# A change to a kernel

A Trainium2 kernel in Tile. Each change is traced through the code before it is run; then its result is given, and at the end why.

## The inputs

From the reference program:

~~~python
D_MODEL = 1024
BATCH = 1
SEQ = 1024
DEPTH = 2
CHUNK = 64
SB_BLOCK = 128
EPS = 1e-6
GLA_HEADS = 4
GLA_HEAD_K = 64
GLA_HEAD_V = 128
GLA_DK = GLA_HEADS * GLA_HEAD_K
GLA_DV = GLA_HEADS * GLA_HEAD_V
GLA_GATE_RANK = 16
GLA_GATE_NORMALIZER = 16.0
SB_HEADS = 8
SB_HEAD_DIM = 64
SB_D = SB_HEADS * SB_HEAD_DIM
MIX_WIDTH = GLA_DV + SB_D
IN_WIDTH = 2 * GLA_DK + 2 * GLA_DV + GLA_GATE_RANK + 3 * SB_D
CONV_WIDTH = 31
D_FF = -(-8 * D_MODEL // (3 * 256)) * 256
N_EVEN = (DEPTH + 1) // 2
N_ODD = DEPTH // 2
kernel_name = "hybrid_gla_stickbreaking_conformer_trunk"
_drawn_inputs = setup_inputs
def setup_inputs(seed: int = 0) -> dict:
    key = jax.random.key(seed)
    ks = iter(jax.random.split(key, 32))
    def nrm(shape, scale):
        return jax.random.normal(next(ks), shape, jnp.float32) * scale
    def gain(shape):
        return 1.0 + nrm(shape, 0.05)
    return {
        "x": nrm((BATCH, SEQ, D_MODEL), 1.0),
        "mix_norm": gain((DEPTH, D_MODEL)),
        "ffn_norm": gain((DEPTH, D_MODEL)),
        "hy_w_in": nrm((N_EVEN, D_MODEL, IN_WIDTH), D_MODEL ** -0.5),
        "hy_w_gate2": nrm((N_EVEN, GLA_GATE_RANK, GLA_DK), GLA_GATE_RANK ** -0.5),
        "hy_b_gate": nrm((N_EVEN, GLA_DK), 0.1),
        "hy_gla_norm": gain((N_EVEN, GLA_HEAD_V)),
        "hy_sb_q_norm": gain((N_EVEN, SB_HEAD_DIM)),
        "hy_sb_k_norm": gain((N_EVEN, SB_HEAD_DIM)),
        "hy_w_out": nrm((N_EVEN, MIX_WIDTH, D_MODEL), MIX_WIDTH ** -0.5),
        "cv_w_pw1": nrm((N_ODD, D_MODEL, 2 * D_MODEL), D_MODEL ** -0.5),
        "cv_b_pw1": nrm((N_ODD, 2 * D_MODEL), 0.02),
        "cv_w_dw": nrm((N_ODD, CONV_WIDTH, D_MODEL), CONV_WIDTH ** -0.5),
        "cv_b_dw": nrm((N_ODD, D_MODEL), 0.02),
        "cv_ln_g": gain((N_ODD, D_MODEL)),
        "cv_ln_b": nrm((N_ODD, D_MODEL), 0.02),
        "cv_w_pw2": nrm((N_ODD, D_MODEL, D_MODEL), D_MODEL ** -0.5),
        "cv_b_pw2": nrm((N_ODD, D_MODEL), 0.02),
        "ffn_w_gate": nrm((DEPTH, D_MODEL, D_FF), D_MODEL ** -0.5),
        "ffn_w_up": nrm((DEPTH, D_MODEL, D_FF), D_MODEL ** -0.5),
        "ffn_w_down": nrm((DEPTH, D_FF, D_MODEL), D_FF ** -0.5),
    }
def setup_inputs(seed=0):
    import zlib
    import numpy as np
    out = dict(_drawn_inputs(seed))
    spreads = {}
    factors = {'hy_b_gate': 2.747,
     'hy_sb_q_norm': 5.062,
     'hy_sb_k_norm': 5.589,
     'cv_b_pw1': 5.86,
     'cv_b_dw': 3.184,
     'cv_ln_b': 6.247,
     'cv_b_pw2': 3.855,
     'hy_gla_norm': 2.747,
     'cv_ln_g': 2.872}
    for name, (base, spread) in spreads.items():
        noise = np.random.default_rng([zlib.crc32(name.encode()), seed]).standard_normal(out[name].shape)
        drawn = base * np.exp(spread * noise) if base else spread * noise
        out[name] = __import__('jax').numpy.asarray(drawn.astype(out[name].dtype))
    for name, factor in factors.items():
        out[name] = (out[name] * factor).astype(out[name].dtype)
    return out
~~~

## The kernel

This version passes the check below. Parts that the changes do not touch are left out, as marked.

~~~python
from contextlib import ExitStack
import concourse.bass as bass
import concourse.tile as tile
from concourse import mybir
from concourse.masks import make_identity
from concourse._compat import with_exitstack
F32 = mybir.dt.float32
F32R = mybir.dt.float32r
I32 = mybir.dt.int32
BF16 = mybir.dt.bfloat16
AF = mybir.ActivationFunctionType
ALU = mybir.AluOpType
DVE = mybir.EngineType.DVE
PSUM = bass.MemoryType.PSUM
DRAM = bass.MemoryType.DRAM
P = 128
D = 1024
T = 1024
NK = D // P
NT = T // P
# ... lines 21 to 27 stand in the diff
LN_EXP_SET = 6
SIGMOID_SET = 2
BACC = dict(dynamic_dma_scratch_size=1024)
def r32(ap):
    return ap.bitcast(F32)
@with_exitstack
def trunk(ctx, tc, x, mix_norm, ffn_norm, hy_w_in, hy_w_gate2, hy_b_gate, hy_gla_norm,
          hy_sb_q_norm, hy_sb_k_norm, hy_w_out, cv_w_pw1, cv_b_pw1, cv_w_dw, cv_b_dw,
          cv_ln_g, cv_ln_b, cv_w_pw2, cv_b_pw2, ffn_w_gate, ffn_w_up, ffn_w_down, out):
# ... lines 37 to 39 left out
    const = ctx.enter_context(tc.tile_pool(name="const", bufs=1))
    hold = ctx.enter_context(tc.tile_pool(name="hold", bufs=1))
    dram = ctx.enter_context(tc.tile_pool(name="dram", bufs=1, space=DRAM))
    ident = const.tile([P, P], F32, name="ident")
    make_identity(nc, ident)
# ... lines 45 to 65 left out
    mixg = [va[:, 8 * l:8 * l + 8] for l in range(2)]
    gq, gk, g_gla, b_gate = va[:, 16:17], va[:, 17:18], va[:, 18:19], va[:, 19:21]
    ffng = [vb[:, 8 * l:8 * l + 8] for l in range(2)]
    b_pw1, b_dw, ln_g, ln_b = vb[:, 16:32], vb[:, 32:40], vb[:, 40:48], vb[:, 48:56]
    def split(hi, lo, src, scale=None, eng=None):
        if scale is None:
            nc.scalar.copy(hi, src)
            (eng or nc.vector).tensor_sub(lo, src, r32(hi))
        else:
            nc.scalar.mul(hi, src, scale)
            nc.vector.scalar_tensor_tensor(lo, src, scale, r32(hi), op0=ALU.mult, op1=ALU.subtract)
    small = ctx.enter_context(tc.tile_pool(name="small", bufs=2))
    weights_es = ctx.enter_context(ExitStack())
    raw_p = weights_es.enter_context(tc.tile_pool(name="raw", bufs=2))
    ws_p = weights_es.enter_context(tc.tile_pool(name="ws", bufs=8))
# ... lines 81 to 88 left out
        for _ in range(3):
# ... lines 90 to 94 left out
    def h_tile(name):
        return hold.tile([P, NK, TH], F32R, name=name, tag="h", bufs=4)
    ACT2, BOTH = [nc.scalar.mul] * 2, [nc.scalar.mul, nc.vector.tensor_scalar_mul]
    def norm_stats(xt, junk, name):
        ss = small.tile([P, 8], F32, name=f"ss_{name}", tag="ss")
        s4 = small.tile([P, 4], F32, name=f"s4_{name}", tag="s4")
        rs = small.tile([P, 4], F32, name=f"rs_{name}", tag="rs")
        for i in range(4):
            for j in range(2):
                nc.scalar.activation(junk[i][j], xt[i][:, 512 * j:512 * j + 512], AF.Square,
                                     accum_out=ss[:, 4 * j + i:4 * j + i + 1])
        nc.vector.tensor_add(s4, ss[:, 0:4], ss[:, 4:8])
        inv_sqrt(rs, s4, 1.0 / D, name)
        return rs
# ... lines 109 to 113 left out
        hi, lo = h_tile(f"hh_{name}"), h_tile(f"hl_{name}")
# ... lines 115 to 120 left out
    def load_cols(w, c0, name, n=256):
        raw = raw_p.tile([P, NK, n], F32, name=f"raw_{name}", tag="raw")
        nc.sync.dma_start(raw, w[:, c0:c0 + n].rearrange("(k p) c -> p k c", p=P))
        return raw
    def load_rows(w, r0, n, j, name):
        raw = raw_p.tile([P, n, 512], F32, name=f"raw_{name}", tag="raw")
        nc.sync.dma_start(raw, w[r0:r0 + P * n, 512 * j:512 * j + 512].rearrange("(k p) c -> p k c", p=P))
        return raw
    def parts(raw_ap, name, shape=(P, NK, P)):
        hi = ws_p.tile(list(shape), F32R, name=f"wh_{name}", tag="ws")
        lo = ws_p.tile(list(shape), F32R, name=f"wl_{name}", tag="ws")
        split(hi, lo, raw_ap, eng=weight_engine[0])
        return hi, lo
    weight_engine = [nc.vector]
    def interleave(main, filler):
        res, done = [], 0
        for i, step in enumerate(main):
            res.append(step)
            n = (len(filler) * (i + 1)) // len(main)
            res += filler[done:n]
            done = n
        return res
    marks = []
    def run(steps):
        ready = [s for s in steps if isinstance(s, tuple)]
        got = {}
        def fetch():
            if ready:
                s = ready.pop(0)
                got[id(s)] = s[0]()
        fetch()
        for s in steps:
            if isinstance(s, tuple):
                w = got.pop(id(s))
                fetch()
                s[1](w)
                marks.append(next(i for i in reversed(nc.cur_bb.bb.instructions) if i.engine == DVE))
            else:
                s()
    def mm3(ps, sh, sl, mh, ml, first, last, **kw):
        nc.tensor.matmul(ps, sh, mh, start=first, stop=False, **kw)
        nc.tensor.matmul(ps, sh, ml, start=False, stop=False, **kw)
        nc.tensor.matmul(ps, sl, mh, start=False, stop=last, **kw)
    def down(w, r0, acts, xt, tiles, ps, tag, j, name):
        n = len(acts)
        def weights():
            raw = load_rows(w, r0, n, j, f"{name}{j}")
            wts = []
            for q in range(0, n, 2):
                m = min(2, n - q)
                hi, lo = parts(raw[:, q:q + m, :], f"{name}{j}{q}", (P, m, 512))
                wts += [(hi[:, e, :], lo[:, e, :]) for e in range(m)]
            return wts
        def body(wts):
            cs = slice(512 * j, 512 * j + 512)
            for i in tiles:
                po = ps.tile([P, 512], F32, name=f"po_{i}_{j}", tag=tag)
                for q in range(n):
                    ah, al = acts[q]()(i)
                    mm3(po, ah, al, *wts[q], q == 0, q == n - 1)
                nc.vector.tensor_add(xt[i][:, cs], xt[i][:, cs], po)
# ... lines 182 to 206 stand in the diff
                            mm3(pm, w[0][:, k, :], w[1][:, k, :], hT()[0][:, k, :], hT()[1][:, k, :],
                                k == 0, k == k0 + 3, skip_group_check=True)
# ... lines 209 to 215 stand in the diff
                prod = pr[1]
            else:
                sigmoid(s, pr[0])
                nc.vector.tensor_mul(s, s, pr[0])
                prod = s
            nc.vector.tensor_mul(prod, s, pr[1])
# ... lines 222 to 237 stand in the diff
                          mybir.DependencyInfo(mybir.DependencyClass.NoSync, mybir.DependencyReason.DATA),
                          reason="activation tables")
    table, users = [], []
    def load_set(set_id):
        ld = nc.scalar.add_instruction(mybir.InstLoadActFuncSet(
            name=nc.get_next_instruction_name(), engine=mybir.EngineType.Activation, act_func_set_id=set_id,
            ins=[], outs=[])).ins
        for i in users + table:
            behind(ld, i)
        users.clear()
        table[:] = [ld]
    def act_in_set(*a, **k):
        i = nc.scalar.activation(*a, **k).ins
        for ld in table:
            behind(i, ld)
        users.append(i)
# ... lines 254 to 256 left out
    dr = lambda name, shape: dram.tile(shape, F32, name=name)
    sr_d = dr("sr_d", [4, P, T])
    gq_d = dr("gq_d", [P, 2, T])
    ke_d = dr("ke_d", [P, 2, T])
    gv_d = dr("gv_d", [T, 512])
    q_d = dr("q_d", [4, P, T])
# ... lines 263 to 269 stand in the diff
            t = x_tile(f"xr{i}")[:, 0:D]
            nc.sync.dma_start(t, xin[i * P:(i + 1) * P, :])
            xres[i] = t
    def out_project(h, ps, ft):
        oT = []
        def load(g):
            if not oT:
                oT.extend((h_tile(f"oTh{h}"), h_tile(f"oTl{h}")))
            for c in range(4 * g, 4 * g + 4):
                o = ft(f"ot{c}{h}")
                nc.sync.dma_start(o, o_d[c, :, TH * h:TH * h + TH])
                split(oT[0][:, c, :], oT[1][:, c, :], o)
        res = []
        for g in (1, 0):
            acts = [lambda c=c: lambda i: (oT[0][:, c, sub(i)], oT[1][:, c, sub(i)]) for c in range(4 * g, 4 * g + 4)]
            res.append(lambda g=g: load(g))
            res += [down(hy_w_out[0], 512 * g, acts, xres, range(4 * h, 4 * h + 4), ps, "b", j, f"wo{g}{h}")
                    for j in range(2)]
        return res
    with ExitStack() as es:
        ftp = es.enter_context(tc.tile_pool(name="ft1", bufs=5))
        tp = es.enter_context(tc.tile_pool(name="t1", bufs=8))
        bcp = es.enter_context(tc.tile_pool(name="bc1", bufs=6))
        wtp = es.enter_context(tc.tile_pool(name="wt1", bufs=2))
        gp = es.enter_context(tc.tile_pool(name="g1", bufs=1))
        psp = es.enter_context(tc.tile_pool(name="ps1", bufs=1, space=PSUM))
        class Ps:
            BUFS = {"a": 2, "b": 2, "zw": 3, "o": 1}
            def tile(self, shape, dt, name, tag):
                return psp.tile(shape, dt, name=name, tag=tag, bufs=self.BUFS[tag])
        ps = Ps()
        psum = lambda tag, name: ps.tile([P, 512], F32, name, tag)
        ft = lambda name: ftp.tile([P, 512], F32, name=name, tag="ft")
# ... lines 303 to 334 left out
        hT = []
# ... lines 336 to 341 left out
            def weights():
                raw = load_cols(w_in, c0, f"{name}{h}")
                return [parts(raw[:, :, P * c:P * c + P], f"{name}{h}{c}") for c in range(2)]
            def body(ws):
                for c, w in enumerate(ws):
                    pm = psum("a", f"pm_{name}_{c}{h}")
                    for k in range(NK):
                        mm3(pm, w[0][:, k, :], w[1][:, k, :], hT[h][0][:, k, :], hT[h][1][:, k, :],
                            k == 0, k == NK - 1)
                    consume(c, pm)
# ... lines 352 to 410 left out
            def weights():
                raw = load_cols(w_in, 512 + 256 * c, f"gv{c}{h}")
                return [parts(raw[:, 4 * kk:4 * kk + 4, :], f"gv{c}{h}{kk}", (P, 4, 256)) for kk in range(2)]
            def body(ws):
                for i in range(4 * h, 4 * h + 4):
                    pm = psum("a", f"pm_gv{c}{i}")[:, 0:256]
                    hh, hl = hT[i // 4]
                    for k in range(NK):
                        wh, wl = ws[k // 4]
                        mm3(pm, hh[:, k, sub(i)], hl[:, k, sub(i)], wh[:, k % 4, :], wl[:, k % 4, :],
                            k == 0, k == NK - 1)
                    vt = ft(f"gv_{c}{i}")[:, 0:256]
                    nc.scalar.copy(vt, pm)
                    nc.sync.dma_start(gv_d[P * i:P * i + P, 256 * c:256 * c + 256], vt)
# ... lines 425 to 596 left out
        def gla_tile(i):
# ... lines 598 to 618 left out
            for n in range(2):
                pu = psum(gt[n], f"pu{i}{n}")
                rw = slice(64 * n, 64 * n + 64)
                for c in range(2):
                    cs = slice(256 * c, 256 * c + 256)
                    ks = slice(P * c, P * c + P)
# ... lines 625 to 632 left out
            on = gp.tile([P, 512], F32, name=f"on{i}", tag="on", bufs=4)
            gla_o[i] = on
            for c in range(2):
                po = psum(gt[2], f"pgo{i}{c}")
# ... lines 637 to 644 left out
        def gla_out(i):
            on = gla_o[i]
            tk = slice(P * i, P * i + P)
            ss = gp.tile([P, 4], F32, name=f"gss{i}", tag="gss", bufs=2)
# ... lines 649 to 652 left out
            rs = gp.tile([P, 4], F32, name=f"grs{i}", tag="grs", bufs=2)
            inv_sqrt(rs, ss, 1.0 / P, f"g{i}")
            nc.vector.tensor_mul(on.rearrange("p (h v) -> p h v", h=4), on.rearrange("p (h v) -> p h v", h=4),
                                 rs.unsqueeze(2).to_broadcast([P, 4, P]))
            sr = t_tile(f"ssr{i}")
            nc.sync.dma_start(sr.rearrange("p (c t) -> p c t", c=4), sr_d[:, :, tk].rearrange("c p t -> p c t"))
            pt = psum("zw", f"pot{i}")
            for hd in range(4):
                nc.tensor.transpose(pt[:, P * hd:P * hd + P], on[:, P * hd:P * hd + P], ident)
            nc.vector.scalar_tensor_tensor(sr, pt, g_gla, sr, op0=ALU.mult, op1=ALU.mult)
# ... lines 663 to 669 left out
        def ffn_in():
            xn = [x_tile(f"xn_f0{i}") for i in range(4)]
            xn = [[t[:, 0:512], t[:, 512:D]] for t in xn]
            hf.extend(norm_half(xres[0:4], xn, norm_stats(xres[0:4], xn, "f00"), ffng[0], ps, ["b"], "f00",
                                BOTH))
        hf = []
        act = lambda name: x_tile(name, F32R)[:, 0:T]
        def first(f):
            def run_first():
                with tc.high_priority(2000):
                    f()
            return run_first
# ... lines 682 to 688 stand in the diff
        lx0, lxa = (lambda: load_x(0)), (lambda: xa.append(load_xa(1)))
        norm1 = lambda: input_norm(1, input_stats(1))
        q, k, v, gv, r = [[[f(p2, h) for h in range(2)] for p2 in range(2)]
                          for f in (sb_q, lambda p2, h: sb_k(p2, h), sb_v, gla_v, gate_r)]
# ... lines 693 to 698 left out
        first_mul = list(last_mul)
        run([q[0][0], lxa, load_columns, k[0][0], norm1, q[1][0], k[1][0], (gate_weights, gla_gate), v[0][0],
             use_sigmoid] + a0[:2] + [v[1][0]] + a0[2:4] + [gkk[0]] + a0[4:6] + [gqq[0]] + a0[6:8] + [gv[0][0]]
            + a0[8:10] + [gv[1][0]] + g0[:1] + a0[10:12] + [r[0][0]] + g0[1:2] + a0[12:14] + [r[1][0]] + g0[2:3]
# ... lines 703 to 722 stand in the diff
        u_pairs = lambda name: [[u_tile(f"{name}{i}{j}")[:, 0:512] for j in range(2)] for i in range(4)]
        def norm(h, gcol, name):
# ... lines 725 to 732 stand in the diff
            nc.sync.dma_start(wr[0:TAPS, :], cv_w_dw[0, :, 512 * hh:512 * hh + 512])
            pw = ps.tile([P, 512], F32, name=f"pwd{hh}", tag="n")
            for k in range(4):
                nc.tensor.transpose(pw[:, 32 * k:32 * k + TAPS], wr[0:TAPS, P * k:P * k + P], ident[0:TAPS, 0:TAPS])
            nc.vector.tensor_copy(wd[:, 4 * hh:4 * hh + 4, 0:TAPS],
                                  pw[:, 0:P].rearrange("p (k j) -> p k j", j=32)[:, :, 0:TAPS])
        halo = cp.tile([P, NK, TAPS - 1], F32, name="halo")
        us = {}
        def pw1_steps(h, hT):
            raws = {}
            def weights(c):
                if c % 2 == 0:
                    for t in range(2):
                        raws[t] = load_cols(cv_w_pw1[0], D * t + P * c, f"p{c}{t}{h}")
                return [parts(raws[t][:, :, P * (c % 2):P * (c % 2) + P], f"p{c}{t}{h}") for t in range(2)]
            def chunk(c, ws):
                u = u_tile(f"u{c}{h}")
# ... lines 750 to 755 left out
                for t, w in enumerate(ws):
                    pm = ps.tile([P, 512], F32, name=f"pp{c}{h}{t}", tag="a")
                    for k in range(NK):
                        mm3(pm, w[0][:, k, :], w[1][:, k, :], hT()[0][:, k, :], hT()[1][:, k, :], k == 0, k == NK - 1)
                    pr.append(pm)
                sg = ft(f"sg{c}{h}")
                nc.scalar.activation(sg, pr[1], AF.Sigmoid, bias=b_pw1[:, NK + c:NK + c + 1])
                nc.vector.scalar_tensor_tensor(u[:, TAPS - 1:], pr[0], b_pw1[:, c:c + 1], sg,
                                               op0=ALU.add, op1=ALU.mult)
                if h == 0:
                    nc.gpsimd.tensor_copy(halo[:, c, :], u[:, TH:TH + TAPS - 1])
            return [(lambda c=c: weights(c), lambda ws, c=c: chunk(c, ws)) for c in range(NK)]
        cT, sums = {}, {}
        def conv_steps(h, chunks, on_pool=()):
            def piece(c, j0, j1):
                u = us[h, c]
                if j0 == 0:
                    cT[h, c] = cvp.tile([P, TH], F32, name=f"cv{h}{c}", tag="cv")
                    sums[h, c] = cT[h, c] if c in on_pool else ps.tile([P, TH], F32, name=f"cs{h}{c}", tag="cv")
                acc = sums[h, c]
                for j in range(j0, j1):
                    tap, w = u[:, j:j + TH], wd[:, c, j:j + 1]
# ... lines 778 to 781 left out
                            m = cvp.tile([P, TH], F32, name=f"tap{h}{c}{j}", tag="tap", bufs=2)
# ... lines 783 to 793 left out
        def layer_norm(h, res):
            xn = {}
            def stats(i):
# ... lines 797 to 800 left out
                mv, rs, nb = lv[:, 0:2], lv[:, 2:3], lv[:, 3:4]
                pl = []
                for j in range(2):
                    pt = ps.tile([P, 512], F32, name=f"plt{h}{i}{j}", tag="n")
                    for k in range(4):
                        nc.tensor.transpose(pt[:, sub(k)], cT[h, 4 * j + k][:, sub(i)], ident)
                    nc.vector.bn_stats(bst[:, j, :], pt)
                    pl.append(pt)
                nc.vector.bn_aggr(mv, bst)
                inv_sqrt(rs, mv[:, 1:2], 1.0, f"l{h}{i}")
                nc.vector.scalar_tensor_tensor(nb, mv[:, 0:1], -1.0, rs, op0=ALU.mult, op1=ALU.mult)
                for j in range(2):
                    nc.scalar.activation(xn[i][j], pl[j], AF.Identity, scale=rs, bias=nb)
            def swish(k):
                if k == 0:
                    res.extend((h_tile(f"sh{h}"), h_tile(f"sl{h}")))
                pt = ps.tile([P, 512], F32, name=f"pls{h}{k}", tag="n")
                for i in range(4):
                    nc.tensor.transpose(pt[:, sub(i)], xn[i][k // 4][:, sub(k)], ident)
                s = ft(f"ls{h}{k}")
                nc.scalar.activation(s, pt, AF.Silu, scale=ln_g[:, k:k + 1], bias=ln_b[:, k:k + 1])
                split(res[0][:, k, :], res[1][:, k, :], s)
            return [lambda i=i: stats(i) for i in range(4)] + [lambda k=k: swish(k) for k in range(NK)]
        def pw2(h, sT):
            res = []
            for g in range(2):
                acts = [lambda k=k: lambda i: (sT[0][:, k, sub(i)], sT[1][:, k, sub(i)])
                        for k in range(4 * g, 4 * g + 4)]
                res += [down(cv_w_pw2[0], 512 * g, acts, xres, range(4 * h, 4 * h + 4), ps, "b", j, f"q{g}{h}")
                        for j in range(2)]
            return res
        def add_bias(h):
            bb = act(f"bb{h}").bitcast(F32)
# ... lines 834 to 1002 stand in the diff
_INS = ['x', 'mix_norm', 'ffn_norm', 'hy_w_in', 'hy_w_gate2', 'hy_b_gate', 'hy_gla_norm', 'hy_sb_q_norm',
        'hy_sb_k_norm', 'hy_w_out', 'cv_w_pw1', 'cv_b_pw1', 'cv_w_dw', 'cv_b_dw', 'cv_ln_g', 'cv_ln_b',
        'cv_w_pw2', 'cv_b_pw2', 'ffn_w_gate', 'ffn_w_up', 'ffn_w_down']
def kernel(**inputs):
# ... lines 1007 to 1011 left out
    for name in _INS:
        a = _np.ascontiguousarray(inputs[name])
        arrays[f"in_{name}_dram"] = a
        args.append(nc.dram_tensor(f"in_{name}_dram", a.shape, mybir.dt.from_np(a.dtype), kind="ExternalInput").ap())
    args.append(nc.dram_tensor("out_0_dram", (1, T, D), F32, kind="ExternalOutput").ap())
# ... lines 1017 to 1020 left out
~~~

## The check

Each version is built for the chip and then run in the instruction-level simulator with its race detector on. The run must end, and the outputs must be finite and agree with the reference within bounds. A version can fail by a data race, a semaphore race, a deadlock, NaN or inf, wrong values, a read of memory that it has not written, or a refusal by the build. The simulator fills memory that was never written with NaN and refuses most reads of bytes that still belong to an earlier tile. Tile gives a tile its slot at its first write; tiles of one tag take their slots in the order in which the code first writes them, while other ready work may be reordered; a deadlock over slots is found when the kernel is built.

## Change 1, to the kernel above

~~~diff
--- before.py
+++ after.py
@@ -21,7 +21,7 @@
 TH = T // 2
 DFF = 2816
 NF = DFF // P
-NP = NF // 2
+NPS = (7, NF // 2)
 EPS = 1e-6
 TAPS = 31
 MASKED = -1e30
@@ -182,25 +182,27 @@
         return weights, body
     def sub(i):
         return slice(P * (i % 4), P * (i % 4) + P)
-    def ffn_steps(l, h, hT, xt, ps, ft, act, use_silu, group, last=NF, early=None):
+    def ffn_steps(l, h, hT, xt, ps, ft, act, use_silu, groups, keep=None):
         raws, acts = {}, {}
+        joint = [f for g in groups for f in g[0:len(g) - 1:2]]
         def weights(f):
-            if f % 2 == 0:
-                n = P * min(2, last - f)
-                raws["g"] = load_cols(ffn_w_gate[l], P * f, f"g{l}{f}{h}", n)
-                raws["u"] = load_cols(ffn_w_up[l], P * f, f"u{l}{f}{h}", n)
-            c0 = P * (f % 2)
-            return [parts(raws[t][:, :, c0:c0 + P], f"{t}{l}_{f}_{h}") for t in ("g", "u")]
+            if f not in raws:
+                n = 2 if f in joint else 1
+                pair = {t: load_cols(w[l], P * f, f"{t}{l}{f}{h}", n * P) for t, w in (("g", ffn_w_gate), ("u", ffn_w_up))}
+                for c in range(n):
+                    raws[f + c] = {t: pair[t][:, :, P * c:P * c + P] for t in pair}
+            return [parts(raws[f][t], f"{t}{l}_{f}_{h}") for t in ("g", "u")]
         def chunk(f, ws):
             nm = f"{l}_{f}_{h}"
+            kept = keep is not None and f < NPS[l]
             pr = []
             for t, w in zip(("g", "u"), ws):
                 pr.append(ps.tile([P, 512], F32, name=f"p{t}{nm}", tag="a"))
-                if early is None:
+                if not kept:
                     for k in range(NK):
                         mm3(pr[-1], w[0][:, k, :], w[1][:, k, :], hT()[0][:, k, :], hT()[1][:, k, :],
                             k == 0, k == NK - 1)
-            if early is not None:
+            if kept:
                 for k0 in (0, 4):
                     for t, (pm, w) in enumerate(zip(pr, ws)):
                         for k in range(k0, k0 + 4):
@@ -209,7 +211,7 @@
                         if k0 == 0:
                             m1 = ft(f"m{t}{nm}")
                             nc.scalar.copy(m1, pm)
-                            nc.sync.dma_start(early[t, f], m1)
+                            nc.sync.dma_start(keep[t, f], m1)
             s = ft(f"s{nm}")
             if use_silu:
                 nc.scalar.activation(s, pr[0], AF.Silu)
@@ -222,16 +224,14 @@
             at = act(f"a{nm}")
             split(at[:, 0:TH], at[:, TH:T], prod)
             acts[f] = lambda i: (at[:, sub(i)], at[:, TH + P * (i % 4):TH + P * (i % 4) + P])
-        steps, late, f = [], [], 0
-        while f < last:
-            n = min(group, last - f)
-            for c in range(f, f + n):
+        steps, late = [], []
+        for g in groups:
+            for q, c in enumerate(g):
                 steps.append((lambda c=c: weights(c), lambda ws, c=c: chunk(c, ws)))
-                if c == f + 1:
+                if q == min(1, len(g) - 1):
                     steps += late
-            late = [down(ffn_w_down[l], P * f, [lambda c=c: acts[c] for c in range(f, f + n)], xt,
-                         range(4 * h, 4 * h + 4), ps, "b", j, f"d{l}_{f}_{h}") for j in range(2)]
-            f += n
+            late = [down(ffn_w_down[l], P * g[0], [lambda c=c: acts[c] for c in g], xt,
+                         range(4 * h, 4 * h + 4), ps, "b", j, f"d{l}_{g[0]}_{h}") for j in range(2)]
         return steps + late
     def behind(later, earlier):
         tc.add_manual_dep(later, earlier.name,
@@ -263,7 +263,7 @@
     k_d = dr("k_d", [4, P, T])
     v_d = dr("v_d", [4, P, NT, P])
     o_d = dr("o_d", [8, P, T])
-    m1_d = dr("m1_d", [2, NP, P, TH])
+    m1_d = [dr(f"m1_d{l}", [2, NPS[l], P, TH]) for l in range(2)]
     xres = [None] * NT
     def load_x(h):
         for i in range(4 * h, 4 * h + 4):
@@ -682,7 +682,8 @@
         a0, a1, g0, g1, o0, o1 = [[first(s) for s in f(h)] for f in (sb_steps, gla_steps, gla_out_steps)
                                   for h in range(2)]
         w0 = out_project(0, ps, lambda name: bcp.tile([P, T], F32, name=name, tag="bc")[:, 0:512])
-        f0 = ffn_steps(0, 0, lambda: hf, xres, ps, ft, act, False, 2)
+        f0 = ffn_steps(0, 0, lambda: hf, xres, ps, ft, act, False,
+                       [[0, 1], [2, 3], [4, 5], [6], [14, 15], [16, 17], [18]], m1_d[0])
         input_norm(0, input_stats(0))
         use_ln_exp = lambda: load_set(LN_EXP_SET)
         use_sigmoid = lambda: load_set(SIGMOID_SET)
@@ -703,20 +704,186 @@
             + a0[14:] + [q[0][1]] + g0[3:] + [v[0][1]] + o0[:2] + [q[1][1]] + o0[2:] + [v[1][1], gkk[1], lx0]
             + w0[0:1] + [gqq[1]] + w0[1:3] + [use_ln_exp, k[0][1], k[1][1], use_sigmoid] + w0[3:4] + [gv[0][1]]
             + w0[4:] + [gv[1][1], r[0][1], r[1][1]]
-            + a1[:2] + [ffn_in] + interleave(f0[:-12], interleave(a1[2:], g1 + o1)) + f0[-12:])
+            + a1[:2] + [ffn_in] + interleave(f0[:-4], interleave(a1[2:], g1 + o1)) + f0[-4:])
     cvp = ctx.enter_context(tc.tile_pool(name="cv2", bufs=8))
+    def psum_pools(es, name, banks):
+        pools = {t: es.enter_context(tc.tile_pool(name=f"{name}{t}", bufs=n, space=PSUM)) for t, n in banks}
+        class Ps:
+            def tile(self, shape, dt, name, tag):
+                return pools[tag].tile(shape, dt, name=name, tag=tag)
+        return Ps()
+    def token_sums(l, hi_lo, ps, tags, ft, tiles, t3=None):
+        hi_lo = [hi_lo, (h_tile(f"hh_f{l}1"), h_tile(f"hl_f{l}1"))]
+        b11, b21, b12, b22 = [[[m[:, k, :] for k in ks] for m in hl] for hl in hi_lo for ks in (range(4), range(4, 8))]
+        t2 = [[cvp.tile([P, TH], F32R, name=f"t2_{l}{m}{k}", tag="cv") for k in range(4)] for m in range(2)]
+        xt, gcol = xres[4:8], ffng[l]
+        xn = [[tiles[2 * i + j] for j in range(2)] for i in range(4)]
+        rs = norm_stats(xt, xn, f"f{l}1")
+        for j in range(2):
+            for i in range(4):
+                BOTH[i % 2](xn[i][j], xt[i][:, 512 * j:512 * j + 512], rs[:, i:i + 1])
+        for k in range(4):
+            pt = []
+            for kk in (k, k + 4):
+                pt.append(ps.tile([P, 512], F32, name=f"pt_f{l}1_{kk}", tag=tags[k % 2]))
+                for i in range(4):
+                    nc.tensor.transpose(pt[-1][:, sub(i)], xn[i][kk // 4][:, sub(kk)], ident)
+            g1, g2 = gcol[:, k:k + 1], gcol[:, k + 4:k + 5]
+            r2, r3 = ft(f"r2_{l}{k}"), ft(f"r3_{l}{k}")
+            r1 = cvp.tile([P, TH], F32, name=f"r1_{l}{k}", tag="tap", bufs=2)
+            sub1 = lambda out, in0, g, in1: nc.vector.scalar_tensor_tensor(out, in0, g, in1, op0=ALU.mult, op1=ALU.subtract)
+            nc.scalar.mul(r2, pt[1], g2)
+            nc.scalar.mul(b22[0][k], pt[1], g2)
+            sub1(r3, pt[0], g1, r2)
+            if t3 is not None:
+                split(b12[0][k], b12[1][k], pt[0], g1)
+            sub1(pt[0], pt[0], g1, r32(b11[0][k]))
+            nc.vector.tensor_sub(r1, pt[0], r32(b11[1][k]))
+            sub1(r2, pt[1], g2, r1)
+            split(t2[0][k], t2[1][k], r2, eng=nc.gpsimd)
+            sub1(b22[1][k], pt[1], g2, r32(b22[0][k]))
+            for t, r in ((t3 or b12, r3), (b11, r1)):
+                split(t[0][k], t[1][k], r, eng=nc.gpsimd)
+        return (b11, t2, t3 or b12, b21, b22), hi_lo[1]
+    def five_products(l, blocks, es, order):
+        NP = NPS[l]
+        pools = {}
+        for nm, bufs in order:
+            pools[nm] = es.enter_context(tc.tile_pool(name=f"{nm}3{l}", bufs=bufs))
+        ap3, sp3, fp3, wp3 = [pools[nm] for nm in ("act", "s", "ft", "w")]
+        ps = psum_pools(es, f"ps3{l}", (("b", 2), ("a", 6)))
+        ft = lambda name: fp3.tile([P, 512], F32, name=name, tag="ft")
+        s_tile = lambda name: sp3.tile([P, 512], F32, name=name, tag="s")
+        act = lambda name: ap3.tile([P, T], F32R, name=name, tag="a")
+        k1, k2 = slice(0, 4), slice(4, 8)
+        t1, t2, t3, t4, b22 = blocks
+        before_t4 = marks[-2]
+        def token_sum4(k):
+            r = ft(f"t4_{l}{k}")
+            i = nc.vector.tensor_add(r, r32(t4[0][k]), r32(t4[1][k]))
+            behind(i.ins, before_t4)
+            nc.vector.tensor_sub(r, r, r32(t2[0][k]))
+            nc.vector.tensor_sub(r, r, r32(t2[1][k]))
+            split(t4[0][k], t4[1][k], r, eng=nc.gpsimd)
+        def product(pm, w, b, first=True, alone=False):
+            for k in range(4):
+                mm3(pm, w[0][:, k, :], w[1][:, k, :], b[0][k], b[1][k], first and k == 0, k == 3,
+                    skip_group_check=not alone)
+        def pair_weights(w, t, f):
+            nm = f"{'gu'[t]}{l}{f}"
+            raw = raw_p.tile([P, 2, NK, P], F32, name=f"raw_{nm}", tag="raw")
+            for e in range(2):
+                c0 = P * (NP * e + f)
+                nc.sync.dma_start(raw[:, e], w[:, c0:c0 + P].rearrange("(k p) c -> p k c", p=P))
+            a1, a2 = raw[:, 0], raw[:, 1]
+            u = ft(f"m{nm}")
+            nc.sync.dma_start(u, m1_d[l][t, f])
+            s1 = wp3.tile([P, 4, P], F32, name=f"s1{nm}", tag="w")
+            nc.vector.tensor_add(s1, a2[:, k1, :], a2[:, k2, :])
+            nc.vector.tensor_sub(a2[:, k1, :], a2[:, k1, :], a1[:, k1, :])
+            nc.vector.tensor_sub(a1[:, k1, :], s1, a1[:, k1, :])
+            nc.vector.tensor_sub(a1[:, k2, :], a1[:, k2, :], a1[:, k1, :])
+            s24, s3a = parts(a1, f"s24{nm}"), parts(a2, f"s3a{nm}")
+            ws1 = ws_p.tile([P, NK, P], F32R, name=f"ws1{nm}", tag="ws")
+            split(ws1[:, k1, :], ws1[:, k2, :], s1)
+            part = lambda w, k: (w[0][:, k, :], w[1][:, k, :])
+            return u, part(s24, k1), part(s3a, k1), (ws1[:, k1, :], ws1[:, k2, :]), part(s24, k2), part(s3a, k2)
+        def pair_products(ws, nm, done):
+            u, s2, s3, s1, s4, a22 = ws
+            pm = lambda i: ps.tile([P, 512], F32, name=f"ps{i}{nm}", tag="a")
+            p1, p3, p2 = pm(1), pm(3), pm(2)
+            product(p1, s2, t2, alone=True)
+            product(p3, s1, t1)
+            nc.vector.tensor_add(u, u, p1)
+            v = ft(f"v{nm}")
+            nc.vector.tensor_add(v, u, p3)
+            product(p2, s3, t3)
+            done(1, 1, p2, v)
+            product(p3, s4, b22, first=False)
+            done(0, 1, p3, u)
+            product(p2, a22, t4, first=False)
+            done(1, 0, p2, u)
+        at = {}
+        def pair_steps(f):
+            s = {}
+            def gate(ws):
+                def done(i, j, pm, add):
+                    s[i, j] = s_tile(f"s{f}{i}{j}")
+                    nc.vector.tensor_add(s[i, j], add, pm)
+                    nc.scalar.activation(s[i, j], s[i, j], AF.Silu)
+                pair_products(ws, f"g{l}{f}", done)
+            def up(ws):
+                def done(i, j, pm, add):
+                    c = ft(f"c{f}{i}{j}")
+                    nc.vector.tensor_add(c, add, pm)
+                    nc.vector.tensor_mul(s[i, j], s[i, j], c)
+                    at[NP * i + f, j] = act(f"ap{f}{i}{j}")
+                    split(at[NP * i + f, j][:, 0:TH], at[NP * i + f, j][:, TH:T], s[i, j])
+                pair_products(ws, f"u{l}{f}", done)
+            return [(lambda: pair_weights(ffn_w_gate[l], 0, f), gate), (lambda: pair_weights(ffn_w_up[l], 1, f), up)]
+        down_parts = {}
+        def pair_down(f, js, halves):
+            def weights():
+                if (f, 0) not in down_parts:
+                    raw = raw_p.tile([P, 2, D], F32, name=f"raw_dp{l}{f}", tag="raw")
+                    for e in range(2):
+                        nc.sync.dma_start(raw[:, e, :], ffn_w_down[l][P * (NP * e + f):P * (NP * e + f + 1), :])
+                    down_parts[f, 0] = raw
+                    down_parts[f, 1] = {}
+                raw, got = down_parts[f, 0], down_parts[f, 1]
+                for j in js:
+                    if j not in got:
+                        got[j] = parts(raw[:, :, 512 * j:512 * j + 512], f"dp{l}{f}{j}", (P, 2, 512))
+                return got
+            def body(got):
+                for j in js:
+                    cs = slice(512 * j, 512 * j + 512)
+                    for i in [4 * h + q for h in halves for q in range(4)]:
+                        po = ps.tile([P, 512], F32, name=f"po_{i}_{j}", tag="b")
+                        chunks = (0, 1) if i >= 4 else (1,)
+                        for e in chunks:
+                            a = at[NP * e + f, i // 4]
+                            mm3(po, a[:, sub(i)], a[:, TH + P * (i % 4):TH + P * (i % 4) + P], got[j][0][:, e, :],
+                                got[j][1][:, e, :], e == chunks[0], e == 1)
+                        nc.vector.tensor_add(xres[i][:, cs], xres[i][:, cs], po)
+            return weights, body
+        steps, late = [lambda k=k: token_sum4(k) for k in range(4)], []
+        for f in range(NP):
+            mats = pair_steps(f)
+            steps += mats[:1] + late + mats[1:]
+            if l == 0 and f == NP - 1:
+                late = [pair_down(f, (0, 1), (h,)) for h in range(2)]
+            else:
+                late = [pair_down(f, (j,), (0, 1)) for j in range(2)]
+        return steps, late
+    hT = {}
+    with ExitStack() as mid:
+        weight_engine[0] = nc.vector
+        tp3 = mid.enter_context(tc.tile_pool(name="t3", bufs=1))
+        t3 = tp3.tile([P, 2, 4, TH], F32R, name="t3")
+        with ExitStack() as es:
+            ap = es.enter_context(tc.tile_pool(name="act0", bufs=3))
+            ftp = es.enter_context(tc.tile_pool(name="ft0", bufs=3))
+            xp = es.enter_context(tc.tile_pool(name="xn0", bufs=8))
+            ps = psum_pools(es, "ps0", (("b", 2), ("a", 4), ("n", 2)))
+            ft = lambda name: ftp.tile([P, 512], F32, name=name, tag="ft")
+            act = lambda name: ap.tile([P, T], F32R, name=name, tag="a")
+            f0 = ffn_steps(0, 0, lambda: hf, xres, ps, ft, act, True, [[19, 20, 21]])
+            load_x(1)
+            run(f0[:2] + out_project(1, ps, ft) + f0[2:3])
+            xn = [xp.tile([P, 512], F32, name=f"xn_f01{i}", tag="x") for i in range(8)]
+            blocks, hT["f01"] = token_sums(0, hf, ps, ("n", "a"), ft, xn, [[t3[:, m, k, :] for k in range(4)] for m in range(2)])
+            run(f0[3:])
+        with ExitStack() as es:
+            steps, late = five_products(0, blocks, es, (("act", 4), ("s", 4), ("ft", 6), ("w", 2)))
+            run(steps + late)
     with ExitStack() as es:
         weight_engine[0] = nc.gpsimd
+        up = es.enter_context(tc.tile_pool(name="u2", bufs=11))
         ftp = es.enter_context(tc.tile_pool(name="ft2", bufs=3))
-        ap = es.enter_context(tc.tile_pool(name="act2", bufs=7))
-        up = es.enter_context(tc.tile_pool(name="u2", bufs=10))
+        ap = es.enter_context(tc.tile_pool(name="act2", bufs=6))
         cp = es.enter_context(tc.tile_pool(name="c2", bufs=1))
-        psp2 = es.enter_context(tc.tile_pool(name="ps2", bufs=1, space=PSUM))
-        class Ps2:
-            BUFS = {"a": 3, "b": 2, "n": 2, "cv": 1}
-            def tile(self, shape, dt, name, tag):
-                return psp2.tile(shape, dt, name=name, tag=tag, bufs=self.BUFS[tag])
-        ps = Ps2()
+        ps = psum_pools(es, "ps2", (("b", 2), ("a", 3), ("cv", 1), ("n", 2)))
         ft = lambda name: ftp.tile([P, 512], F32, name=name, tag="ft")
         act = lambda name: ap.tile([P, T], F32R, name=name, tag="a")
         u_tile = lambda name: up.tile([P, TAPS - 1 + TH], F32, name=name, tag="u")
@@ -725,8 +892,6 @@
             xn = u_pairs(f"xn_{name}")
             xt = xres[4 * h:4 * h + 4]
             return norm_half(xt, xn, norm_stats(xt, xn, name), gcol, ps, ["n"], name, ACT2)
-        load_x(1)
-        run(out_project(1, ps, ft))
         wd = cp.tile([P, NK, 32], F32, name="wd")
         for hh in range(2):
             wr = ft(f"wdrow{hh}")
@@ -834,169 +999,30 @@
             nc.sync.dma_start(bb, cv_b_pw2[0].partition_broadcast(P))
             for i in range(4 * h, 4 * h + 4):
                 nc.gpsimd.tensor_add(xres[i], xres[i], bb)
-        hT = {}
         def norm_step(h, gcol, name):
             return lambda: hT.update({name: norm(h, gcol, name)})
         p0 = pw1_steps(0, lambda: hT["c0"])
         p1 = pw1_steps(1, lambda: hT["c1"])
         s0, s1 = [], []
         ln0, ln1 = layer_norm(0, s0), layer_norm(1, s1)
-        f01 = ffn_steps(0, 1, lambda: hT["f01"], xres, ps, ft, act, True, 4)
-        f10 = ffn_steps(1, 0, lambda: hT["f10"], xres, ps, ft, act, True, 4, NP, m1_d)
-        c0 = conv_steps(0, range(NK))
+        f01 = ffn_steps(0, 1, lambda: hT["f01"], xres, ps, ft, act, True, [[14, 15, 16, 17], [18, 19, 20, 21]])
+        f10 = ffn_steps(1, 0, lambda: hT["f10"], xres, ps, ft, act, True,
+                        [[0, 1, 2], [3, 4], [5, 6, 7], [8, 9, 10]], m1_d[1])
+        c0 = interleave(conv_steps(0, (0, 2, 3, 5, 6, 7)), conv_steps(0, (1, 4), (1, 4)))
         c1 = [interleave(conv_steps(1, cs), conv_steps(1, (q,), (q,))) for cs, q in (((0, 2), 1), ((3, 5, 6, 7), 4))]
-        block = lambda hi, lo, ks: ([hi[:, k, :] for k in ks], [lo[:, k, :] for k in ks])
-        blocks, raw_t1 = {}, []
-        def token_sums():
-            hha, hla = hT["f10"]
-            hhb, hlb = h_tile("hh_f11"), h_tile("hl_f11")
-            t2 = [[cvp.tile([P, TH], F32R, name=f"t2_{m}{k}", tag="cv") for k in range(4)] for m in range(2)]
-            for nm, hi, lo in (("1", hha, hla), ("2", hhb, hlb)):
-                blocks["1" + nm], blocks["2" + nm] = [block(hi, lo, ks) for ks in (range(4), range(4, 8))]
-            blocks["t2"] = t2
-            xt, xn, gcol = xres[4:8], u_pairs("xn_f11"), ffng[1]
-            rs = norm_stats(xt, xn, "f11")
-            for j in range(2):
-                for i in range(4):
-                    nc.scalar.mul(xn[i][j], xt[i][:, 512 * j:512 * j + 512], rs[:, i:i + 1])
-            for k in range(4):
-                pt = []
-                for kk in (k, k + 4):
-                    pt.append(ps.tile([P, 512], F32, name=f"pt_f11_{kk}", tag="n"))
-                    for i in range(4):
-                        nc.tensor.transpose(pt[-1][:, sub(i)], xn[i][kk // 4][:, sub(kk)], ident)
-                g1, g2 = gcol[:, k:k + 1], gcol[:, k + 4:k + 5]
-                r2, r3 = ft(f"r2_{k}"), ft(f"r3_{k}")
-                if k < 2:
-                    r1 = cvp.tile([P, TH], F32, name=f"r1_{k}", tag="tap", bufs=2)
-                else:
-                    r1 = u_tile(f"r1_{k}")[:, 0:TH]
-                raw_t1.append(r1)
-                b11, b12, b22 = [[m[k] for m in blocks[b]] for b in ("11", "12", "22")]
-                nc.scalar.mul(r2, pt[1], g2)
-                nc.scalar.mul(b22[0], pt[1], g2)
-                nc.vector.scalar_tensor_tensor(r3, pt[0], g1, r2, op0=ALU.mult, op1=ALU.subtract)
-                nc.vector.scalar_tensor_tensor(pt[0], pt[0], g1, r32(b11[0]), op0=ALU.mult, op1=ALU.subtract)
-                nc.vector.tensor_sub(r1, pt[0], r32(b11[1]))
-                nc.vector.scalar_tensor_tensor(r2, pt[1], g2, r1, op0=ALU.mult, op1=ALU.subtract)
-                split(t2[0][k], t2[1][k], r2, eng=nc.gpsimd)
-                nc.vector.scalar_tensor_tensor(b22[1], pt[1], g2, r32(b22[0]), op0=ALU.mult, op1=ALU.subtract)
-                split(b12[0], b12[1], r3, eng=nc.gpsimd)
-        def token_sum1():
-            for k in range(4):
-                split(blocks["11"][0][k], blocks["11"][1][k], raw_t1[k], eng=nc.gpsimd)
         q0 = pw2(0, s0)
-        run([norm_step(0, mixg[1], "c0"), lambda: add_bias(0)] + p0[:2] + [norm_step(1, ffng[0], "f01")]
-            + interleave(p0[2:] + f01[:25], c0) + interleave(f01[25:31], ln0) + f01[31:]
+        run([norm_step(0, mixg[1], "c0"), lambda: add_bias(0)] + f01[:2] + p0[:2]
+            + interleave(p0[2:] + f01[2:9], c0) + interleave(f01[9:], ln0)
             + [norm_step(1, mixg[1], "c1"), lambda: add_bias(1)] + q0[:2] + p1[:2]
             + interleave(p1[2:4] + q0[2:], c1[0])
-            + [norm_step(0, ffng[1], "f10")] + interleave(p1[4:] + f10[:9], c1[1])
-            + interleave(f10[9:12] + f10[14:15], ln1) + pw2(1, s1) + [token_sums] + f10[12:14] + [token_sum1] + f10[15:])
+            + [norm_step(0, ffng[1], "f10")] + interleave(p1[4:] + f10[:12], c1[1])
+            + interleave(f10[12:14] + f10[16:17], ln1) + pw2(1, s1))
+        xn = [t for pair in u_pairs("xn_f11") for t in pair]
+        blocks, _ = token_sums(1, hT["f10"], ps, ("n", "a"), ft, xn)
+        run(f10[14:16] + f10[17:])
     with ExitStack() as es:
         weight_engine[0] = nc.vector
-        ap3 = es.enter_context(tc.tile_pool(name="act3", bufs=6))
-        sp3 = es.enter_context(tc.tile_pool(name="s3", bufs=4))
-        fp3 = es.enter_context(tc.tile_pool(name="ft3", bufs=6))
-        wp3 = es.enter_context(tc.tile_pool(name="w3", bufs=2))
-        psp3 = es.enter_context(tc.tile_pool(name="ps3", bufs=1, space=PSUM))
-        class Ps3:
-            BUFS = {"a": 6, "b": 2}
-            def tile(self, shape, dt, name, tag):
-                return psp3.tile(shape, dt, name=name, tag=tag, bufs=self.BUFS[tag])
-        ps = Ps3()
-        ft = lambda name: fp3.tile([P, 512], F32, name=name, tag="ft")
-        s_tile = lambda name: sp3.tile([P, 512], F32, name=name, tag="s")
-        act = lambda name: ap3.tile([P, T], F32R, name=name, tag="a")
-        k1, k2 = slice(0, 4), slice(4, 8)
-        t1, t2, t3, t4, b22 = [blocks[b] for b in ("11", "t2", "12", "21", "22")]
-        before_t4 = marks[-2]
-        def token_sum4(k):
-            r = ft(f"t4_{k}")
-            i = nc.vector.tensor_add(r, r32(t4[0][k]), r32(t4[1][k]))
-            behind(i.ins, before_t4)
-            nc.vector.tensor_sub(r, r, r32(t2[0][k]))
-            nc.vector.tensor_sub(r, r, r32(t2[1][k]))
-            split(t4[0][k], t4[1][k], r, eng=nc.gpsimd)
-        def product(pm, w, b, first=True, alone=False):
-            for k in range(4):
-                mm3(pm, w[0][:, k, :], w[1][:, k, :], b[0][k], b[1][k], first and k == 0, k == 3,
-                    skip_group_check=not alone)
-        def pair_weights(w, t, f):
-            nm = f"{'gu'[t]}{f}"
-            raw = raw_p.tile([P, 2, NK, P], F32, name=f"raw_{nm}", tag="raw")
-            for e in range(2):
-                c0 = P * (NP * e + f)
-                nc.sync.dma_start(raw[:, e], w[:, c0:c0 + P].rearrange("(k p) c -> p k c", p=P))
-            a1, a2 = raw[:, 0], raw[:, 1]
-            u = ft(f"m{nm}")
-            nc.sync.dma_start(u, m1_d[t, f])
-            s1 = wp3.tile([P, 4, P], F32, name=f"s1{nm}", tag="w")
-            nc.vector.tensor_add(s1, a2[:, k1, :], a2[:, k2, :])
-            nc.vector.tensor_sub(a2[:, k1, :], a2[:, k1, :], a1[:, k1, :])
-            nc.vector.tensor_sub(a1[:, k1, :], s1, a1[:, k1, :])
-            nc.vector.tensor_sub(a1[:, k2, :], a1[:, k2, :], a1[:, k1, :])
-            s24, s3a = parts(a1, f"s24{nm}"), parts(a2, f"s3a{nm}")
-            ws1 = ws_p.tile([P, NK, P], F32R, name=f"ws1{nm}", tag="ws")
-            split(ws1[:, k1, :], ws1[:, k2, :], s1)
-            part = lambda w, k: (w[0][:, k, :], w[1][:, k, :])
-            return u, part(s24, k1), part(s3a, k1), (ws1[:, k1, :], ws1[:, k2, :]), part(s24, k2), part(s3a, k2)
-        def pair_products(ws, nm, done):
-            u, s2, s3, s1, s4, a22 = ws
-            pm = lambda i: ps.tile([P, 512], F32, name=f"ps{i}{nm}", tag="a")
-            p1, p3, p2 = pm(1), pm(3), pm(2)
-            product(p1, s2, t2, alone=True)
-            product(p3, s1, t1)
-            nc.vector.tensor_add(u, u, p1)
-            v = ft(f"v{nm}")
-            nc.vector.tensor_add(v, u, p3)
-            product(p2, s3, t3)
-            done(1, 1, p2, v)
-            product(p3, s4, b22, first=False)
-            done(0, 1, p3, u)
-            product(p2, a22, t4, first=False)
-            done(1, 0, p2, u)
-        at = {}
-        def pair_steps(l, f):
-            s = {}
-            def gate(ws):
-                def done(i, j, pm, add):
-                    s[i, j] = s_tile(f"s{f}{i}{j}")
-                    nc.vector.tensor_add(s[i, j], add, pm)
-                    nc.scalar.activation(s[i, j], s[i, j], AF.Silu)
-                pair_products(ws, f"g{f}", done)
-            def up(ws):
-                def done(i, j, pm, add):
-                    c = ft(f"c{f}{i}{j}")
-                    nc.vector.tensor_add(c, add, pm)
-                    nc.vector.tensor_mul(s[i, j], s[i, j], c)
-                    at[NP * i + f, j] = act(f"ap{f}{i}{j}")
-                    split(at[NP * i + f, j][:, 0:TH], at[NP * i + f, j][:, TH:T], s[i, j])
-                pair_products(ws, f"u{f}", done)
-            return [(lambda: pair_weights(ffn_w_gate[l], 0, f), gate), (lambda: pair_weights(ffn_w_up[l], 1, f), up)]
-        raw_d = {}
-        def pair_down(l, f, j):
-            def weights():
-                if j == 0:
-                    raw_d[f] = raw_p.tile([P, 2, D], F32, name=f"raw_dp{f}", tag="raw")
-                    for e in range(2):
-                        nc.sync.dma_start(raw_d[f][:, e, :], ffn_w_down[l][P * (NP * e + f):P * (NP * e + f + 1), :])
-                return parts(raw_d[f][:, :, 512 * j:512 * j + 512], f"dp{f}{j}", (P, 2, 512))
-            def body(ws):
-                cs = slice(512 * j, 512 * j + 512)
-                for i in range(NT):
-                    po = ps.tile([P, 512], F32, name=f"po_{i}_{j}", tag="b")
-                    chunks = (0, 1) if i >= 4 else (1,)
-                    for e in chunks:
-                        a = at[NP * e + f, i // 4]
-                        mm3(po, a[:, sub(i)], a[:, TH + P * (i % 4):TH + P * (i % 4) + P], ws[0][:, e, :], ws[1][:, e, :],
-                            e == chunks[0], e == 1)
-                    nc.vector.tensor_add(xres[i][:, cs], xres[i][:, cs], po)
-            return weights, body
-        steps, late = [lambda k=k: token_sum4(k) for k in range(4)], []
-        for f in range(NP):
-            mats = pair_steps(1, f)
-            steps += mats[:1] + late + mats[1:]
-            late = [pair_down(1, f, j) for j in range(2)]
+        steps, late = five_products(1, blocks, es, (("act", 6), ("s", 4), ("ft", 10), ("w", 2)))
         store = lambda j: [nc.sync.dma_start(xout[i * P:(i + 1) * P, 512 * j:512 * j + 512],
                                              xres[i][:, 512 * j:512 * j + 512]) for i in range(NT)]
         run(steps + [late[0], lambda: store(0), late[1], lambda: store(1)])
~~~

### Trace

1. Hunks in order.
- `NP` becomes `NPS = (7, 11)`.
- `ffn_steps` takes `groups` and `keep`; `joint` picks the 256-column loads (tag "raw", 2 slots); `kept` selects the split accumulation and the store to `keep[t, f]`; `late` follows `q == min(1, len(g)-1)`.
- `m1_d` becomes two DRAM tiles, `[2,7,P,TH]` and `[2,11,P,TH]`.
- The first-stage `f0` covers chunks 0-6 and 14-18; its tail is `f0[-4:]`.
- New `psum_pools`, `token_sums`, `five_products`; a new middle stage with pools t3, act0, ft0, xn0; u2 10→11, act2 7→6.
- `load_x(1)` and `out_project(1)` move to the middle stage.
- `f01`, `f10` and `c0` are regrouped; the last stage calls `five_products(1)` with ft 10.

2. Is every layer-0 chunk summed once per half? Half 0: 0-6 and 14-18 in stage one, 19-21 in the middle, and 7-13 from `done(1, 0, ...)` with `chunks = (1,)` for `i < 4`. Half 1: 0-13 from the pairs (`NP*e + f`, f=0 gives 0 and 7, f=6 gives 6 and 13), and 14-21 from `f01`. That is 22 in each half. Layer 1 keeps 0-10 plain and 11 pairs.

3. Who writes `m1_d[l][t, f]`? `kept` holds for f 0-6 in stage one and f 0-10 in `f10`. `pair_weights` reads f in `range(NP)`, the same ranges, traced later on the same DRAM tile. The mid-group `nc.scalar.copy(m1, pm)` reads a bank that one group owns. The Trainium skill, "PSUM — Partial Sum Buffer", allows a synchronised read of a partial sum and says ScalarE accesses leave the written-bits alone, so k=4..7 with `start=False` adds.

4. Can "raw" deadlock? A joint load holds both slots until `weights(f+1)`, so no other raw load may lie between the two. `joint` gives 0,2,4,14,16; 19; 14,16,18,20; 0,3,5,8.
- `f01` runs 14,15,16,17,18,19,d,d,20,21,d,d. The cut `[:2]` ends a pair. The cut at 9 separates 20 and 21 only by conv pieces, whose printed lines load no raw tile.
- `f10` runs 0,1,2,3,4,d,d,5,6,d,d,7,8,9,d,d,10,d,d. The cuts at 12, 14 and 16 leave 8,9 adjacent.
- In the middle stage `f0[:2]` is 19,20, ahead of `out_project`.
Every pair is consecutive among the raw loaders.

5. Do the act slots suffice? act0 has 3 slots and 19,20,21 are live until `f0[3:]`; `out_project` takes none. act2 has 6: 14-19 are live before the downs at indices 6,7, and `bb0` is freed by its GpSimd adds. In `f10`, 5-10 are live until `f10[14:16]`, again 6, and `pw2` and `token_sums` take no act tile. act30 has 4: the order gate(f), down(f-1), up(f) frees three tiles before three more are written. Each count meets its limit.

6. Does tag "h" (4 slots) close? `hf` (2) plus `oT` of half 1 (2) fill it. `hh_f01`/`hl_f01` follow the `wo` downs that release `oT`. Norm "c0" takes the slots of `hf` after the five products. `s0` follows `p0`, "c1" follows chunk 21, "f10" follows `q0`, `s1` follows `p1`, and `hh_f11` follows `pw2(1)`. Each release depends only on work traced earlier.

7. Are overwritten blocks still needed? `split(b11, r1)` now runs inside `token_sums`. The last plain readers are chunk 21 (`f0[2:3]`) and chunk 10 (`f10[16:17]`), both traced before the call. `token_sum4` overwrites `b21` of the same tiles later still. `hT["f01"]` must hold the plain norm: `split(b12[0][k], b12[1][k], pt[0], g1)` writes k 0-3 before `sub1(pt[0], pt[0], ...)` overwrites the bank, the `b22` lines write k 4-7, and `r3` goes to `t3`. All 2×4 blocks of `t3` are written over k=0..3 before `product(p2, s3, t3)`. The unpacking order (half 0 low, half 0 high, half 1 low, half 1 high) matches `b11, b21, b12, b22`, and the returned tuple matches `t1, t2, t3, t4, b22`.

8. Are the operands legal? The GpSimd halves of `split` in `token_sums` read `r1`, `r2`, `r3` and `r32(hi)`, all in SBUF. Each `sub1` and the scaled `split` take one PSUM tensor input on VectorE. `BOTH[1]` is SBUF to SBUF with a `[P,1]` scalar. The `pt` pairs alternate between "n" (2 banks) and "a" (4 or 3), two at a time. Bank totals are 2+4+2, 2+6 and 2+3+1+2, each 8.

9. Does the last layer-0 down overrun "ws" (8 slots)? `up(6)` holds 5 tiles and the prefetch adds 4, so the ninth waits. `ws1` is freed by `product(p3, s1, t1)`, which needs no new ws tile, so other ready work proceeds and the slot opens. The second step finds `got` filled and loads nothing; the halves (0,) and (1,) cover `xres` 0-7 once.

10. Residual order: `token_sums(0)` norms `xres[4:8]` after `load_x(1)` and the four `wo` downs. Norm "c0" follows the middle stage, and "c1" follows `f01[10:12]`. The tag "cv" has 8 slots, which `t2` fills until the five products end; `cT` starts afterwards. Tag "tap" frees `r1` within its own k.

11. Is `us[0, c]` present when conv asks? The piece count is left out. With n pieces per chunk, 8n fillers spread over 13 steps. After step 0 (chunk 2 made) about 0.6n are done, none beyond chunks 0 and 1. Chunk 3 starts near 2.7n, at step 4; chunk 5 starts near 4n, at step 6, and chunk 4 later. All eight chunks exist by step 5.

12. SBUF per partition, for the pools that differ. The old second stage took 6144 + 28672 + 10×2176 + 1024 + 960 = 58560 bytes over the same outer pools. The middle stage takes 16384 + 12288 + 6144 + 16384 = 51200. The layer-0 products take 16384 + 16384 + 8192 + 12288 + 4096 = 57344. The new second stage takes 23936 + 6144 + 24576 + 1984 = 56640. The last takes 24576 + 8192 + 20480 + 4096 = 57344. All lie below 58560.

13. `before_t4 = marks[-2]` is the last DVE instruction of the first down in `f0[3:]` for layer 0, and of `f10[17]` for layer 1. The edge points backwards in trace order and forms no cycle. `inv_sqrt`, `sigmoid`, `x_tile` and the attention steps are left out.

14. No fault was found in the printed lines. The tightest places are the exactly full act pools and tag "h", closed by the counts in steps 5 and 6. The riskiest new access is the read of `hT["f01"]` in chunks 14-21, closed by `split(b12[0][k], b12[1][k], pt[0], g1)` together with `t3 or b12`. A slot deadlock through omitted lines remains the main residual risk. The version is expected to pass.

Verdict before the run: it passes the check (chance of passing: 85 in 100).

### Result

The version passed the check.

## Why change 1 passed

A near version deadlocked:

~~~text
DeadlockException: Deadlock detected!
Tile raw_p000_10623 (needed by I-10624, InstDMACopy from kernel.py::123) is waiting for a slot of tag 'raw' of pool 'raw' (bufs=2); all of that tag's slots are held by raw_g0141_10504, raw_u0141_10506.
If the tiles on a line above must be live at the same time, raise bufs= for their tag or give some of them another tag.
  line 1043, in kernel: with tile.TileContext(nc, schedule_with_timeline_sim=True) as tc:
~~~

From that version to this one:

~~~diff
--- before.py
+++ after.py
@@ -185,8 +185,8 @@
     def ffn_steps(l, h, hT, xt, ps, ft, act, use_silu, groups, keep=None):
         raws, acts = {}, {}
-        order = [f for g in groups for f in g]
+        joint = [f for g in groups for f in g[0:len(g) - 1:2]]
         def weights(f):
             if f not in raws:
-                n = 2 if f + 1 in order else 1
+                n = 2 if f in joint else 1
                 pair = {t: load_cols(w[l], P * f, f"{t}{l}{f}{h}", n * P) for t, w in (("g", ffn_w_gate), ("u", ffn_w_up))}
                 for c in range(n):
@@ -1012,6 +1012,6 @@
         c1 = [interleave(conv_steps(1, cs), conv_steps(1, (q,), (q,))) for cs, q in (((0, 2), 1), ((3, 5, 6, 7), 4))]
         q0 = pw2(0, s0)
-        run([norm_step(0, mixg[1], "c0"), lambda: add_bias(0)] + f01[:1] + p0[:2]
-            + interleave(p0[2:] + f01[1:9], c0) + interleave(f01[9:], ln0)
+        run([norm_step(0, mixg[1], "c0"), lambda: add_bias(0)] + f01[:2] + p0[:2]
+            + interleave(p0[2:] + f01[2:9], c0) + interleave(f01[9:], ln0)
             + [norm_step(1, mixg[1], "c1"), lambda: add_bias(1)] + q0[:2] + p1[:2]
             + interleave(p1[2:4] + q0[2:], c1[0])
~~~

The tightest place is tag "raw" with `bufs=2`. A joint load, `n = 2`, fills both slots with the gate and up columns of two chunks, and they stay held until `parts(raws[f][t], ...)` has run for the second chunk. The deciding rule, from the code and the message: no other "raw" load may be traced between the two chunks of a joint pair.

The near version cut the list at `f01[:1] + p0[:2]`. Chunk 14 loaded both `raw_g0141` and `raw_u0141`, and the next fetch was `raw_p000` of `p0`. The message names exactly these three tiles. Chunk 15, which releases the pair, is traced after `p0` and likely cannot overtake it, because "ws" tiles are first written in code order. `f01[:2]` and `f01[2:9]` keep 14 and 15 adjacent.

That cut alone answers the message, since 14 is joint under both rules. `joint` closes a second exposure (not run): `f + 1 in order` would pair 18 with 19 in `[[14, 15], [16, 17], [18]]` only if 19 were listed, but in `f10` it pairs (2,3), (4,5), (6,7), (8,9), the first two across groups, with the downs' `load_rows` between 4's fetch and 5's and between 6's and 7's. `g[0:len(g) - 1:2]` keeps every pair inside one group: 0, 3, 5, 8.

On a chip. No chip run of this version is shown, and a pass in the simulator leaves that open.

The trace in hindsight. Step 4 decided it: it listed the joint loads and tested cuts, including `f01[:2]`, the very cut whose `[:1]` form deadlocked.

The pass settles, for the build and the simulator, the exactly full act pools (step 5), tag "h" (step 6), the ninth "ws" tile (step 9) and the space (step 12).

Step 4 rested on left-out conv and attention lines loading no "raw" tile, step 6 on the left-out `norm_half`, step 11 on an assumed equal piece count per chunk and the left-out `us` assignment, step 12 on an assumed padding of the u tiles, and step 13 on the last DVE instruction being the down's add.

To carry over. When one load fills every slot of a tag for two later steps and a change re-slices or interleaves the step list, write the list out by index and check that no other load of that tag falls between the two steps at any cut.
